# A change to a kernel

A Trainium2 kernel in raw Bass. Each change is traced through the code before it is run; then its result is given, and at the end why.

## The inputs

From the reference program:

~~~python
D_MODEL = 1024
BATCH = 1
SEQ = 2048
DEPTH = 1
DEC_BATCH = 8
DEC_SEQ = 8
PAST_LEN = 4096
PAGE_SIZE = 128
GLA_HEADS = 8
GLA_DK = 32
GLA_DV = 64
GLA_LOW_RANK = 16
GLA_GATE_NORM = 16.0
GLA_CHUNK = 64
SWA_HEADS = 8
SWA_KV_HEADS = 2
SWA_DIM = 64
WINDOW = 128
SWA_BLOCK = 128
MIX_WIDTH = GLA_HEADS * GLA_DV + SWA_HEADS * SWA_DIM
D_FF = -(-8 * D_MODEL // (3 * 256)) * 256
PLE_DIM = 256
EPS = 1e-6
IN_SPLITS = (GLA_HEADS * GLA_DK, GLA_HEADS * GLA_DK, GLA_HEADS * GLA_DV, GLA_HEADS * GLA_DV,
             GLA_LOW_RANK, SWA_HEADS * SWA_DIM, SWA_KV_HEADS * SWA_DIM, SWA_KV_HEADS * SWA_DIM)
D_IN = sum(IN_SPLITS)
kernel_name = "hymba_gla_swa_sink_alibi_decode_step"
_drawn_inputs = setup_inputs
def setup_inputs(seed: int = 0) -> dict:
    key = jax.random.key(seed)
    ks = jax.random.split(key, 24)
    f32 = jnp.float32
    def nrm(k, shape, scale):
        return jax.random.normal(k, shape, f32) * scale
    def gain(k, n):
        return 1.0 + 0.05 * jax.random.normal(k, (DEPTH, n), f32)
    w_buf = min(WINDOW, PAST_LEN)
    return {
        "x_prompt": nrm(ks[0], (BATCH, SEQ, D_MODEL), 1.0),
        "x_sample": nrm(ks[1], (DEC_BATCH, DEC_SEQ, D_MODEL), 1.0),
        "p_prompt": nrm(ks[2], (DEPTH, BATCH, SEQ, PLE_DIM), 1.0),
        "p_sample": nrm(ks[3], (DEPTH, DEC_BATCH, DEC_SEQ, PLE_DIM), 1.0),
        "state_gla": nrm(ks[4], (DEPTH, DEC_BATCH, GLA_HEADS, GLA_DK, GLA_DV), 0.5),
        "cache_swa_k": nrm(ks[5], (DEPTH, DEC_BATCH, w_buf, SWA_KV_HEADS, SWA_DIM), 1.0),
        "cache_swa_v": nrm(ks[6], (DEPTH, DEC_BATCH, w_buf, SWA_KV_HEADS, SWA_DIM), 1.0),
        "w_pre_mix": gain(ks[7], D_MODEL),
        "w_in": nrm(ks[8], (DEPTH, D_MODEL, D_IN), D_MODEL ** -0.5),
        "gla_gate_up": nrm(ks[9], (DEPTH, GLA_LOW_RANK, GLA_HEADS * GLA_DK), GLA_LOW_RANK ** -0.5),
        "gla_gate_b": nrm(ks[10], (DEPTH, GLA_HEADS * GLA_DK), 0.1),
        "gla_norm_w": gain(ks[11], GLA_DV),
        "swa_sinks": nrm(ks[12], (DEPTH, SWA_HEADS), 1.0),
        "w_out": nrm(ks[13], (DEPTH, MIX_WIDTH, D_MODEL), MIX_WIDTH ** -0.5),
        "w_post_mix": gain(ks[14], D_MODEL),
        "w_pre_ffn": gain(ks[15], D_MODEL),
        "w_gate": nrm(ks[16], (DEPTH, D_MODEL, D_FF), D_MODEL ** -0.5),
        "w_up": nrm(ks[17], (DEPTH, D_MODEL, D_FF), D_MODEL ** -0.5),
        "w_down": nrm(ks[18], (DEPTH, D_FF, D_MODEL), D_FF ** -0.5),
        "w_post_ffn": gain(ks[19], D_MODEL),
        "w_ple_gate": nrm(ks[20], (DEPTH, D_MODEL, D_MODEL), D_MODEL ** -0.5),
        "w_ple_proj": nrm(ks[21], (DEPTH, PLE_DIM, D_MODEL), PLE_DIM ** -0.5),
    }
def setup_inputs(seed=0):
    import zlib
    import numpy as np
    out = dict(_drawn_inputs(seed))
    spreads = {}
    factors = {'swa_sinks': 2.744}
    for name, (base, spread) in spreads.items():
        noise = np.random.default_rng([zlib.crc32(name.encode()), seed]).standard_normal(out[name].shape)
        drawn = base * np.exp(spread * noise) if base else spread * noise
        out[name] = __import__('jax').numpy.asarray(drawn.astype(out[name].dtype))
    for name, factor in factors.items():
        out[name] = (out[name] * factor).astype(out[name].dtype)
    return out
~~~

## The kernel

This version passes the check below. Parts that the changes do not touch are left out, as marked.

~~~python
from contextlib import ExitStack
import numpy as np
import concourse.bass as bass
from concourse import mybir
f32 = mybir.dt.float32
f32r = mybir.dt.float32r
u32 = mybir.dt.uint32
ACT = mybir.ActivationFunctionType
ALU = mybir.AluOpType
AX = mybir.AxisListType
P = 128
D_MODEL, SEQ, DEC_BATCH, DEC_SEQ, PLE_DIM, D_FF = 1024, 2048, 8, 8, 256, 2816
HEADS, DK, DV, LOW_RANK, KV_HEADS, SWA_DIM, WINDOW = 8, 32, 64, 16, 2, 64, 128
GATE_NORM, EPS = 16.0, 1e-6
CHUNKS = 4
LR_COLS, LR_SETS = 32, 4
PT = SEQ // CHUNKS
TILES = PT // P
NT = CHUNKS * TILES
DB = 2
NS = DEC_BATCH // DB
DT = DB * DEC_SEQ
SAMPLE = DEC_BATCH * DEC_SEQ
WIDE = PT + SAMPLE
HW = WIDE // 2
KM = D_MODEL // P
# ... lines 27 to 34 left out
ZQ, ZK, ZV, ZSQ, ZSK, ZSV, ZG, ZN = 0, 2, 4, 8, 12, 13, 14, 16
# ... lines 36 to 40 left out
def width(c):
    return WIDE if wide(c) else PT
# ... lines 43 to 45 left out
        self.kind, self.c, self.w, self.groups = kind, c, w, groups
# ... lines 47 to 73 left out
N_W = W_PLE + len(PLE_ORDER)
# ... lines 75 to 101 left out
UNITS, FIRST, BOUNDS = [], {}, {}
for _ph in PHASES:
    FIRST[_ph] = len(UNITS)
    UNITS += phase_units(*_ph)
# ... lines 106 to 114 stand in the diff
NG = G0[-1]
GROUP = {(_u.kind, _u.c, _m) + ((_u.groups[0][1][0][0] // 4,) if _u.kind == "dn" else ()): G0[_n] + _i
         for _n, _u in enumerate(UNITS) for _i, (_m, _) in enumerate(_u.groups)}
def done(n):
    return G0[n + 1]
def phase_done(kind, c):
    return G0[BOUNDS[(kind, c)][1]]
# ... lines 122 to 130 left out
for _n, _u in enumerate(UNITS):
    _b = 0
    for _i, (_m, _ks) in enumerate(_u.groups):
        _b += len(_ks)
        _at = PART0[_n] + (_b * PARTS[_n] - 1) // 8 + 1
        EVICT[_at].append((_n, _i))
    if _u.kind == "u":
        _f = _u.groups[0][0]
        _wait = 0
        if _f % 4 == 0 and _f:
            _wait = sum(1 for x in FFN if x[0] == "dn" and x[1] == _f // 4 - 1)
# ... lines 142 to 147 stand in the diff
for _n in range(NU):
    _free = [0, 1] if any(RAW[max(_n - 1, 0):_n + 5]) else [0, 1, 2]
    _s = min(_free, key=lambda s: -1 if _last[s] is None else _last[s])
    SLOT.append(_s)
    BEFORE.append(_last[_s])
    _last[_s] = _n
RAW_IN = [sum(1 for _m in range(_n + 1) if RAW[_m] and SLOT[_m] == SLOT[_n]) for _n in range(NU)]
STORES = RAW_IN
CACHED_IN = [sum(1 for _m in range(_n + 1) if not RAW[_m] and SLOT[_m] == SLOT[_n]) for _n in range(NU)]
FIRST_USE = {}
for _n, _u in enumerate(UNITS):
    FIRST_USE.setdefault(_u.w, _n)
LOADS = [[] for _ in range(NU)]
for _n in range(2, NU):
# ... lines 162 to 166 left out
    else:
        _at = max(_n - 3, 0 if BEFORE[_n] is None else BEFORE[_n] + 1)
        if SLOT[_n] == 2:
            _at = max(_at, max(m for m in range(_n) if RAW[m]))
        assert _at <= _n - 1
    LOADS[max(_at, 0)].append(_n)
NORMS = ["X0", "X1", "X2", "M0", "F0", "P0", "M1", "X3", "F1", "P1", "M2", "F2", "P2", "M3", "F3", "P3"]
# ... lines 174 to 179 stand in the diff
    p = part_of(kind, c, i)
    assert p <= NPART
    BESIDE[p].append(step)
def norm_steps(kind, c, name, sq, mean, nm, per=2, sp=None):
# ... lines 184 to 191 stand in the diff
        if sp is True:
            beside(kind, c, nm + i // per, "sp", name, ks)
# ... lines 194 to 196 left out
    norm_steps(kind, c, name, None, 11, 14, sp=True)
# ... lines 198 to 200 left out
def tile_steps(kind, c, first, stride, tiles, gap=14):
    last = 0
    for i, t in enumerate(tiles):
        n = 16 if t < NT else 10
        off = gap * min(i, TILES) + 8 * max(0, i - TILES)
        for s in range(n):
            last = first + int((off + s) * stride)
            beside(kind, c, last, "tile", t, s)
    return last
def chunk_tiles(c):
# ... lines 211 to 217 stand in the diff
def gate_steps(kind, c, first, of):
    for s in range(9):
# ... lines 220 to 298 left out
        self.sem, self.a, self.b = sem, a, b
# ... lines 300 to 303 left out
def build(nc, A, O):
    ctx = ExitStack()
    with ctx:
        def sb(name, shape, dt=f32):
            return ctx.enter_context(nc.sbuf_tensor(name, shape, dt))
        def sem(name):
            return ctx.enter_context(nc.semaphore(name))
        wh = [sb(f"wh{s}", [P, KM * P], f32r) for s in range(2)]
        wl = [sb(f"wl{s}", [P, KM * P], f32r) for s in range(2)]
# ... lines 313 to 320 stand in the diff
        lev_mask = sb("lev_mask", [P, LEVELS, P // 2], u32)
        keep = sb("keep", [P, WIDE])
        dist = sb("dist", [P, 2, 2, P])
        bias_dec = sb("bias_dec", [P, P + DT])
        sinks = sb("sinks", [P, HEADS])
# ... lines 326 to 332 stand in the diff
        Sd = sb("Sd", [P, DB, 2, 4 * DV])
# ... lines 334 to 351 left out
        def put(region, offset, name, shape, dt=f32, over=0):
            n = int(np.prod(shape[1:])) * 4
            assert offset + n <= SZ[region] + over, (name, offset + n, SZ[region])
            return nc.alloc_sbuf_tensor_at(name, shape, dt, offset=start[region] + offset)
# ... lines 356 to 409 left out
        scd = put("R", sc_at, "scd", [P, P + DT])
        ptd = put("R", sc_at + 1024, "ptd", [P, 2 * P])
        ktok2 = put("R", sc_at + 4096, "ktok2", [P, DB, 2 * P])
        assert r.used <= 2 * w_
        h = Scratch()
        HP = [PT, SAMPLE]
# ... lines 416 to 423 stand in the diff
        ogd = [nc.dram_tensor(f"ogd{c}", [P, 4, width(c)], f32).ap() for c in range(CHUNKS)]
        whd = nc.dram_tensor("whd", [N_W, P, KM * P], f32).ap()
        wld = nc.dram_tensor("wld", [N_W, P, KM * P], f32).ap()
        hd = [nc.dram_tensor(f"hd{c}", [P, KM, width(c)], f32).ap() for c in range(CHUNKS)]
# ... lines 428 to 431 left out
        def banks(b, c, part=slice(0, P)):
            return ps[part, b:b + 2, 0:HW] if wide(c) else ps[part, b, :]
        def halves(c):
            return [(i, slice(i * HW, i * HW + HW)) for i in range(2)] if wide(c) else [(0, slice(0, PT))]
# ... lines 436 to 479 left out
        def key_bank(hf, g):
            return ps[:, g, :] if hf else ps[:, 4 + 2 * g, :]
        def update_at(t, b, q):
            n = 2 * DV * b + DV * q
            return ps[:, 2 if t < NT else 6, n:n + DV]
        def lane(ap, n):
            return ap.rearrange("p (n a) -> p n a", a=1)
        first_in, consts_in, consts_set = sem("first_in"), sem("consts_in"), sem("consts_set")
# ... lines 488 to 494 stand in the diff
        x_in = [sem(f"x_in{k}") for k in range(KM)]
# ... lines 496 to 498 left out
        g_out = [sem(f"g_out{q}") for q in range(2)]
# ... lines 500 to 505 stand in the diff
        a_sig, a_gh, v_gl = sem("a_sig"), sem("a_gh"), sem("v_gl")
# ... lines 507 to 509 left out
        h_sq, h_tanh, h_mean, h_guess, h_gg, h_newt, h_o = (sem("h_sq"), sem("h_tanh"), sem("h_mean"), sem("h_guess"),
# ... lines 511 to 548 left out
        def sq_at(name, k):
            return NORMS.index(name) * KM + k + 1
        def ss_at(name, k):
            return NORMS.index(name) * (KM - 1) + k
# ... lines 553 to 573 left out
        H_O = {c: 4 * (max(i for i, x in enumerate(H_ORD) if x[0] == c) + 1) for c in range(CHUNKS)}
        SPLIT_FREE = {"X0": 0, "X1": 0, "O0": phase_done("z", 1), "X2": phase_done("z", 0), "F0": phase_done("out", 0),
                      "O1": GROUP[("u", 0, KF - 1)] + 1, "P0": phase_done("z", 2), "X3": phase_done("ple", 0),
                      "F1": phase_done("out", 1), "O2": GROUP[("u", 1, KF - 1)] + 1, "P1": phase_done("z", 3),
# ... lines 578 to 584 stand in the diff
                 (pair_mask[:], A["pair_mask"]),
                 (lev_mask[:, :, :], A["lev_mask"]), (keep[:], A["keep"]),
# ... lines 587 to 590 left out
        def _(sp):
            def load_weights(n):
                s, before = SLOT[n], BEFORE[n]
                if RAW[n]:
# ... lines 595 to 600 left out
                    sp.dma_start(w_raw[s][:], A["w"][UNITS[n].w, :, :]).then_inc(w_in[s], 16)
                    return
                if before is not None:
                    sp.wait_ge(gd, done(before))
                    if RAW[before]:
                        sp.wait_ge(w_out[s], 32 * STORES[before])
                if s == 2:
                    split = [m for m in range(n) if RAW[m]][-1]
# ... lines 609 to 616 stand in the diff
                sp.dma_start(whd[UNITS[n].w, :, :], wh[s][:].bitcast(f32)).then_inc(w_out[s], 16)
                sp.wait_ge(w_lod, RAW_NO[n] + 1)
                sp.dma_start(wld[UNITS[n].w, :, :], wl[s][:].bitcast(f32)).then_inc(w_out[s], 16)
# ... lines 620 to 676 left out
            def evict(n, i):
                u = UNITS[n]
                m, g = u.groups[i][0], G0[n] + i
                if u.kind == "z":
                    src = zst[m % 4]
                    sp.wait_ge(*evicted(g))
                    if m >= ZG:
                        sp.dma_start(ogd[u.c][:, m - ZG, :], src[:, 0:width(u.c)]).then_inc(z_out[m % 4], 16)
                        return
                    sp.dma_start(zd[:, m, u.c * PT:(u.c + 1) * PT], src[:, 0:PT]).then_inc(z_out[m % 4], 16)
                    if wide(u.c):
                        sp.dma_start(zds[:, m, :], src[:, PT:WIDE]).then_inc(z_out[m % 4], 16)
# ... lines 689 to 726 left out
            def step(what, *a):
# ... lines 728 to 745 left out
                elif what == "gate" and a[1] in (6, 8):
# ... lines 747 to 749 left out
                    sp.dma_start(zd[:, ZG + q, c * PT:(c + 1) * PT], ga[q][:, 0:PT]).then_inc(g_out[q], 16)
                    if wide(c):
                        sp.dma_start(zds[:, ZG + q, :], ga[q][:, PT:WIDE]).then_inc(g_out[q], 16)
                elif what == "nm" and a[0][0] == "M":
                    name, ks = a
                    c = int(name[1])
                    for k in ks:
                        sp.wait_ge(v_res, add_at(name, k))
                        sp.dma_start(hd[c][:, k, :], mixO[:, k, 0:width(c)]).then_inc(h_out[k], 16)
# ... lines 759 to 799 left out
        def _(gp):
# ... lines 801 to 887 left out
            gp.wait_ge(consts_set, N_SET)
# ... lines 889 to 894 left out
        def _(act):
# ... lines 896 to 902 left out
            def split(n):
# ... lines 904 to 909 left out
                A_(wh[s][:], w_raw[s][:], ACT.Copy).then_inc(w_hi, 1)
            def evict(n, i):
# ... lines 912 to 916 left out
                if u.kind == "z":
# ... lines 918 to 920 left out
                    A_(flat(zst[m % 4][:, 0:width(c)], c), acc(g, c), ACT.Copy, scale=scale).then_inc(ev[g % 2], 1)
                elif u.kind == "out":
                    A_(flat(mixO[:, m, 0:width(c)], c), acc(g, c), ACT.Copy).then_inc(ev[g % 2], 1)
                elif u.kind == "g":
# ... lines 925 to 927 left out
                    A_(flat(ta[:, 0:width(c)], c), acc(g, c), ACT.Tanh, scale=0.5).then_inc(a_sig, 1)
                elif u.kind == "dn":
                    if (16 * KM * c if not wide(c) else 0) > 0:
                        act.wait_ge(y_out, 16 * KM * c if not wide(c) else 0)
                    A_(flat(mF(c, m), c), acc(g, c), ACT.Copy).then_inc(ev[g % 2], 1)
                elif u.kind == "proj":
# ... lines 934 to 938 left out
                    A_(flat(dst, c), acc(g, c), ACT.Copy).then_inc(ev[g % 2], 1)
                elif u.kind == "ple":
# ... lines 941 to 943 left out
                    A_(flat(ta[:, 0:width(c)], c), acc(g, c), ACT.Tanh, scale=0.5).then_inc(ev[g % 2], 1)
            def m_block(u):
                return u.groups[0][1][0][0] // 4
            def late(c, f):
# ... lines 948 to 957 left out
                A_(dst[:, f % 4, :], tb[:, 0:width(c)], ACT.Copy, scale=0.5).then_inc(a_gh, 1)
# ... lines 959 to 968 left out
            def squares(name, ks):
                i = NORMS.index(name)
                n = width(int(name[1]))
                for k in ks:
# ... lines 973 to 975 left out
                            act.wait_ge(v_newt, 3 * i)
# ... lines 977 to 982 stand in the diff
                table(LOGS)
                act.wait_ge(t_mean, i + 1)
                A_(flat(ssq[:, 0:n], c), banks(0, c), ACT.Ln, bias=cols[:, C_EPS:C_EPS + 1]).then_inc(a_guess, 1)
                act.wait_ge(a_guess, 2 * i + 1)
                wait_applied(name)
                A_(rs[:, 0:n], ssq[:, 0:n], ACT.Exp, scale=-0.5).then_inc(a_guess, 1)
# ... lines 989 to 992 left out
            def large(name, ks):
                kind, c = name[0], int(name[1])
                hi = split_at(name)[0]
                for k in ks:
                    if kind in "XF":
                        act.wait_ge(v_nm, NORMS.index(name) * KM + k + 1)
# ... lines 999 to 1028 left out
            def head(c, part, s):
# ... lines 1030 to 1032 left out
                if s == 1:
# ... lines 1034 to 1037 left out
                        act.wait_ge(a_o.sem, a_o.at(t, 1))
                        act.wait_ge(v_put.sem, v_put.at(t, 2 * (L if t < NT else LD)))
# ... lines 1040 to 1051 stand in the diff
                        act.wait_ge(h_mean, 2 * i + jj + 1)
                        A_(hu[part][:, js, :], head_mean(part, jj), ACT.Ln, bias=cols[:, C_EPS:C_EPS + 1]
                           ).then_inc(h_guess, 1)
                    for jj in range(2):
                        js = slice(2 * jj, 2 * jj + 2)
                        act.wait_ge(h_guess, 4 * i + jj + 1)
                        A_(hrs[part][:, js, :], hu[part][:, js, :], ACT.Exp, scale=-0.5).then_inc(h_guess, 1)
# ... lines 1059 to 1077 left out
            def diagonal(t):
# ... lines 1079 to 1082 left out
                A_(dsb[0:w, :], ps[0:w, 3, P:P + HEADS], ACT.Copy).then_inc(a_sv.sem, 1)
                if t_pv.at(t, 0) > 0:
                    act.wait_ge(t_pv.sem, t_pv.at(t, 0))
                A_((vsp[t % 2] if t < NT else vdn)[0:w, :], ps[0:w, 3, 0:P], ACT.Copy).then_inc(a_sv.sem, 1)
            def values(t):
                w = tw(t)
                act.wait_ge(t_vt.sem, t_vt.at(t, 1))
                if t_o.at(t, 0) > 0:
                    act.wait_ge(t_o.sem, t_o.at(t, 0))
                A_(vtok[0:w, :], ps[0:w, 2, :], ACT.Copy).then_inc(a_vt.sem, 1)
            def by_token(t):
                w = tw(t)
                act.wait_ge(t_kt.sem, t_kt.at(t, 1))
                if t < NT:
                    A_(ktok[:], ps[:, 3, 0:2 * P], ACT.Copy).then_inc(a_kt.sem, 1)
                else:
                    A_(ktok2[0:w, :, :].rearrange("p b n -> p (b n)"), ps[0:w, 6, :], ACT.Copy).then_inc(a_kt.sem, 1)
# ... lines 1100 to 1115 left out
            def by_key(t, hf):
                act.wait_ge(t_pt.sem, t_pt.at(t, hf + 1))
                for g in range(2):
                    A_(pt[hf][:, g, :], key_bank(hf, g), ACT.Copy).then_inc(a_pt.sem, 1)
# ... lines 1120 to 1124 left out
            def out_window(t):
                act.wait_ge(t_pv.sem, t_pv.at(t, 1))
                for b, r_ in spans(t):
                    n = 4 * (r_.stop - r_.start)
                    o = tokens(t).start
                    A_(mixO[:, 4:8, o + r_.start:o + r_.stop],
                       ps[:, 2, n * b:n * b + n].rearrange("p (m i) -> p m i", m=4), ACT.Copy).then_inc(a_pv.sem, 1)
# ... lines 1132 to 1160 left out
            def sample_tile(t, s):
                j = t - NT
                if s == 0:
# ... lines 1164 to 1166 left out
                    A_(sqd[:, :].rearrange("p (b m i) -> p m b i", b=DB, m=4),
                       zs(t, ZSQ, ZSQ + 4).rearrange("p m (b i) -> p m b i", b=DB), ACT.Copy).then_inc(a_q.sem, 1)
# ... lines 1169 to 1184 left out
                elif s == 5:
                    by_token(t)
                    act.wait_ge(v_den.sem, v_den.at(t, 2))
                    A_(scd[:], scd[:], ACT.Copy, scale=st_dec[:, 7:8]).then_inc(a_norm.sem, 1)
                elif s == 7:
                    act.wait_ge(t_pt.sem, t_pt.at(t, 1))
                    A_(ptd[:, 0:P], ps[:, 4, 0:P], ACT.Copy).then_inc(a_pt.sem, 1)
                    A_(ptd[0:DT, P:2 * P], ps[0:DT, 4, P:2 * P], ACT.Copy).then_inc(a_pt.sem, 1)
                elif s == 9:
                    out_gla(t)
                    out_window(t)
# ... lines 1196 to 1201 stand in the diff
                    large(*a)
                elif what == "gate":
                    gate(*a)
                elif what == "head":
                    head(*a)
                elif what == "tile":
                    (prompt_tile if a[0] < NT else sample_tile)(*a)
                elif what == "psplit":
# ... lines 1210 to 1213 left out
                    A_(dst, src, ACT.Copy).then_inc(p_hi, 1)
            table(LOGS)
            act.wait_ge(first_in, 16 * len(first_loads))
            act.wait_ge(consts_set, N_SET)
# ... lines 1218 to 1233 left out
        def _(dve):
# ... lines 1235 to 1271 left out
            def late(c, f):
                w = width(c)
                dve.wait_ge(a_gh, c * KF + f + 1)
                hi, lo = (gh3, gl3) if wide(c) else (gh, gl)
                V.scalar_tensor_tensor(lo[:, f % 4, :], tb[:, 0:w], 0.5, hi[:, f % 4, :].bitcast(f32), ALU.mult,
                                       ALU.subtract).then_inc(v_gl, 1)
            def add_squares(name, ks):
                n = width(int(name[1]))
                for k in ks:
                    if k == 0:
                        continue
                    dve.wait_ge(a_sq, sq_at(name, k))
# ... lines 1284 to 1289 stand in the diff
                u = ssq[:, 0:n]
                dve.wait_ge(a_guess, 2 * i + 2)
# ... lines 1292 to 1297 left out
            def apply(name, ks):
# ... lines 1299 to 1308 left out
                if kind in "MP":
                    for k in ks:
                        src = norm_src(name, k)
                        dve.wait_ge(r_in[k], 16 * (ADDS.index(name) + 1))
                        dve.wait_ge(v_nm, i * KM + k + 1)
                        V.tensor_tensor(src, src, residual(name, k), ALU.add).then_inc(v_res, 1)
            def small(name, ks):
                kind, c = name[0], int(name[1])
                hi, lo = split_at(name)
                for k in ks:
# ... lines 1319 to 1322 left out
                    V.tensor_tensor(lo[:, k, :], src, hi[:, k, :].bitcast(f32), ALU.subtract).then_inc(a_lo, 1)
            def gate(c, s):
                n = width(c)
                def pre(q):
                    dve.wait_ge(t_gate, 2 * c + q + 1)
# ... lines 1328 to 1333 stand in the diff
                                    ).then_inc(v_ga, 1)
# ... lines 1335 to 1337 left out
                def sums(q):
                    dve.wait_ge(a_ga, 4 * c + 2 * q + 2)
                    V.scalar_tensor_tensor(gb[q][:, 0:n], ga[q][:, 0:n], 0.0, gb[q][:, 0:n], ALU.min, ALU.subtract
# ... lines 1341 to 1351 left out
            def head(c, part, s):
                i = H_ORD.index((c, part))
                mix = mixO[:, :, PT:WIDE] if part else mixO[:, :, 0:PT]
# ... lines 1355 to 1380 stand in the diff
            def masked_queries(t):
# ... lines 1382 to 1427 left out
            def maxima(t):
# ... lines 1429 to 1437 left out
                V.tensor_tensor(st[:, 4, :], sinks[:], st[:, 2, :], ALU.subtract).then_inc(v_max.sem, 1)
# ... lines 1439 to 1490 left out
            def sample_tile(t, s):
# ... lines 1492 to 1496 left out
                elif s == 2:
# ... lines 1498 to 1502 left out
                    V.tensor_tensor(scd[:], ps[:, 4, 0:P + DT], bias_dec[:], ALU.add).then_inc(v_sc.sem, 1)
# ... lines 1504 to 1509 left out
                    V.tensor_tensor(st_dec[:, 2:3], sink_dec[:], st_dec[:, 5:6], ALU.subtract).then_inc(v_max.sem, 1)
# ... lines 1511 to 1518 left out
                    update(t)
# ... lines 1520 to 1525 stand in the diff
                    apply(*a)
                elif what == "sp":
                    small(*a)
                elif what == "gate":
                    gate(*a)
                elif what == "head":
# ... lines 1532 to 1534 left out
                elif what == "psplit":
                    c, = a
                    dve.wait_ge(p_hi, c + 1)
                    if wide(c):
                        src, hi, lo = p_raw3[:, :, :], ph3[:, :, :], pl3[:, :, :]
                    else:
                        src, hi, lo = p_raw[:, :, :], ph[:, :, :], pl[:, :, :]
                    V.tensor_tensor(lo, src, hi.bitcast(f32), ALU.subtract).then_inc(p_lo, 1)
            for b in zeroed:
                V.memset(b[(slice(None),) * len(b.shape)], 0.0).then_inc(consts_set, 1)
            dve.wait_ge(first_in, 16 * len(first_loads))
# ... lines 1546 to 1551 stand in the diff
            split(1)
            newton("X0")
            for k in range(KM + 1):
                if k < KM:
                    apply("X0", [k])
                if k:
                    small("X0", [k - 1])
# ... lines 1559 to 1569 left out
        def _(pe):
            MM, TR = nc.tensor.matmul, nc.tensor.transpose
# ... lines 1572 to 1589 left out
            def by_part(n, part, first):
                u, g = UNITS[n], G0[n]
                ks = u.groups[0][1]
                todo = [(x, k, blk) for x in range(3) for k, blk in ks]
                if part == 0 and g >= 2:
                    pe.wait_ge(*evicted(g - 2))
                for y in range(24 * part // PARTS[n], 24 * (part + 1) // PARTS[n]):
# ... lines 1597 to 1602 stand in the diff
                        pe.wait_ge(a_lo, split_val(operand_name(u), k))
                    mm = products(n, g, k, blk, (x,), y == 0, y == 23)
                    if y == 23:
                        mm.then_inc(gd, 1)
            def pair(n, part):
                if part == 0:
                    for m in (n, n + 1):
# ... lines 1610 to 1616 stand in the diff
                for b in range(8 * part // total, 8 * (part + 1) // total):
                    k, blk = UNITS[n].groups[0][1][b]
                    pe.wait_ge(a_lo, split_val(operand_name(UNITS[n]), k))
# ... lines 1620 to 1623 left out
            def dense(n, part):
                u = UNITS[n]
                first = n in FIRST.values() or (u.kind == "ple" and UNITS[n - 1].kind == "proj")
                lo_, hi_ = 8 * part // PARTS[n], 8 * (part + 1) // PARTS[n]
                xh, xl = operand(u)
                if n in PAIRED or n - 1 in PAIRED:
                    pair(n if n in PAIRED else n - 1, part if n in PAIRED else PARTS[n - 1] + part)
# ... lines 1631 to 1637 stand in the diff
                        pe.wait_ge(w_lod, RAW_NO[n] + 1)
                if n in BY_PART:
                    by_part(n, part, first)
                    return
                for b in range(lo_, hi_):
# ... lines 1643 to 1656 left out
                    for x, (ww, xx) in enumerate(((wh, xh), (wh, xl), (wl, xh))):
                        for hh, r_ in halves(u.c):
                            out = ps[:, 4 + 2 * (g % 2) + hh, 0:HW] if wide(u.c) else ps[:, 5 + 2 * (g % 2), :]
                            last = MM(out, ww[SLOT[n]][:, w_], xx[:, kk, r_], start=(j == 0 and x == 0),
                                      stop=(j == len(ks) - 1 and x == 2))
                    if j == len(ks) - 1:
# ... lines 1663 to 1671 stand in the diff
                    hi, lo = split_at(f"X{c}")
                    b = 2 if wide(c) else 4
# ... lines 1674 to 1676 left out
                    for hh, r_ in halves(c):
                        for n in range(KM // LR_SETS):
                            for x, part in enumerate((hi, lo)):
                                for j in range(LR_SETS):
                                    k = n * LR_SETS + j
                                    last = MM(ps[LR_COLS * j:LR_COLS * (j + 1), b + hh, 0:r_.stop - r_.start],
                                              w_lr[:, k, :], part[:, k, r_].bitcast(f32), start=(n == 0 and x == 0),
                                              stop=(n == KM // LR_SETS - 1 and x == 1))
                    last.then_inc(t_lr, 1)
                if s in (2, 4):
# ... lines 1687 to 1691 left out
                    for hh, r_ in halves(c):
                        last = MM(ps[:, b + hh, 0:r_.stop - r_.start], gate_up[:, q * P:(q + 1) * P],
                                  ta[:, r_], start=True, stop=True)
                    last.then_inc(t_gate, 1)
# ... lines 1696 to 1712 stand in the diff
                i, w = level_index(t, l), tw(t)
# ... lines 1714 to 1722 left out
                for q in range(2):
                    for r_ in range(2):
                        last = MM(level_bank(r_, l, w)[:, q * 2 * rt:(q + 1) * 2 * rt].rearrange("p (h i) -> p h i", h=2),
                                  kd[i % 4][rows(r_), q, 0:w], qd[i % 4][rows(r_), q, :, 0:rt], start=True, stop=True)
                last.then_inc(t_lev.sem, 1)
            def prompt_scores(t, rnd):
# ... lines 1729 to 1741 left out
                for m in (2 * rnd, 2 * rnd + 1):
                    for g in range(2):
                        last = MM(score_bank(m, g), zt[t % 2][rows(g), ZSQ + m, :], kw[t % 2][rows(g), :, :],
                                  start=True, stop=True)
                last.then_inc(t_sc.sem, 1)
            def first_groups(t):
                return (phase_done("z", 3) - 1, phase_done("z", 3) - 2) if t // TILES == 2 else ()
            def diagonal(t):
# ... lines 1750 to 1754 left out
                for q in range(2):
                    last = MM(ps[0:w, 3, P:P + HEADS].rearrange("p (r q h) -> p q r h", r=2, q=2)[:, q, :, :],
                              qk[:, q, 0:w], head_mask[:].rearrange("p (r h) -> p r h", r=2), start=True, stop=True)
                last.then_inc(t_sv.sem, 1)
            def values(t):
                w = tw(t)
                if a_pv.at(t, 0) > 0:
                    pe.wait_ge(a_pv.sem, a_pv.at(t, 0))
                for j in range(4):
                    last = TR(ps[0:w, 2, j * P:(j + 1) * P], zs(t, ZV + j, ZV + j + 1)[:, 0, :], ident[:])
                last.then_inc(t_vt.sem, 1)
            def by_token(t):
# ... lines 1767 to 1772 left out
                for b, _ in spans(t):
                    for q in range(2):
                        last = TR(ps[0:w, 3 if t < NT else 6, (2 * b + q) * P:(2 * b + q + 1) * P],
                                  ke[:, q, :] if t < NT else ke2[:, b, q, :], ident[:])
                last.then_inc(t_kt.sem, 1)
            def update(t):
# ... lines 1779 to 1783 left out
                for b, _ in spans(t):
                    for q in range(2):
                        for hh in range(4):
                            at, k_ = q * P + DK * hh, 4 * q + hh
                            lhs = ktok[:, at:at + DK] if t < NT else ktok2[0:w, b, at:at + DK]
                            last = MM(update_at(t, b, q)[DK * hh:DK * hh + DK, :], lhs,
                                      vtok[0:w, k_ * DV:(k_ + 1) * DV], start=True, stop=True)
                    last.then_inc(t_u.sem, 1)
            def by_key(t, hf):
                if hf == 0:
                    pe.wait_ge(a_norm.sem, a_norm.at(t, HEADS))
                for g in range(2):
                    for m in range(4):
                        last = TR(key_bank(hf, g)[:, m * P:(m + 1) * P], sc[:, hf, m, g, :], ident[:])
                last.then_inc(t_pt.sem, 1)
            def out_gla(t):
# ... lines 1800 to 1816 left out
                for j in range(4):
                    out = ps[:, 0, j * w:(j + 1) * w]
                    for hh in range(2):
                        hd_ = 2 * j + hh
                        last = MM(out[DV * hh:DV * hh + DV, :], vtok[0:w, hd_ * DV:(hd_ + 1) * DV],
                                  A_t[0:w, head_at(j, hh), 0:w], start=False,
                                  stop=(j == 3))
                last.then_inc(t_o.sem, 1)
            def out_window(t):
# ... lines 1826 to 1828 left out
                for hf in range(2):
                    for g in range(2):
                        last = MM(ps[rows(g), 2, :], v_[hf][:, rows(g)], pt[hf][:, g, :], start=(hf == 0),
                                  stop=(hf == 1))
                last.then_inc(t_pv.sem, 1)
# ... lines 1834 to 1858 left out
            def sample_tile(t, s):
                if s == 1:
# ... lines 1861 to 1863 left out
                    for b in range(DB):
                        for g in range(2):
                            i = 32 * (2 * b + g)
                            last = MM(ps[i:i + 32, 4, 0:P + DT], sqd[:, 32 * b:32 * b + 32], kdec[:, b, g, :],
# ... lines 1868 to 1880 left out
                elif s == 8:
                    out_gla(t)
                    pe.wait_ge(a_pt.sem, a_pt.at(t, 2))
                    for b in range(DB):
                        out = ps[:, 2, 32 * b:32 * b + 32]
                        for g in range(2):
                            i = 32 * (2 * b + g)
                            MM(out[rows(g), :], vdec[:, b, rows(g)], ptd[:, i:i + 32], start=True, stop=False)
                            last = MM(out[rows(g), :], vdn[0:DT, rows(g)], ptd[0:DT, P + i:P + i + 32], start=False,
# ... lines 1890 to 1909 left out
    part = np.arange(P)
# ... lines 1911 to 2036 left out
~~~

## The check

Each version is built for the chip and then run in the instruction-level simulator with its race detector on. The run must end, and the outputs must be finite and agree with the reference within bounds. A version can fail by a data race, a semaphore race, a deadlock, NaN or inf, wrong values, a read of memory that it has not written, or a refusal by the build. The simulator fills memory that was never written with NaN and refuses most reads of bytes that still belong to an earlier tile.

## Change 1, to the kernel above

~~~diff
--- before.py
+++ after.py
@@ -106,9 +106,6 @@
     BOUNDS[_ph] = (FIRST[_ph], len(UNITS))
 NU = len(UNITS)
 PAIRED = [FIRST[("z", 0)], FIRST[("ple", 3)] + 2]
-BY_PART = {_n for _n in range(NU) if len(UNITS[_n].groups) == 1
-           and (any(BOUNDS[_ph][0] <= _n < BOUNDS[_ph][1] for _ph in (("z", 0), ("z", 1))) or _n in FIRST.values())
-           and _n not in PAIRED and _n - 1 not in PAIRED}
 G0 = [0]
 for _u in UNITS:
     G0.append(G0[-1] + len(_u.groups))
@@ -142,6 +139,11 @@
         LATE[PART0[_n + 1 + _wait]].append((_u.c, _f))
 RAW = [any(FIRST[ph] <= _n < BOUNDS[ph][1] for ph in (("z", 0), ("out", 0), ("ffn", 0), ("ple", 0)))
        for _n in range(NU)]
+def _u_kind(n):
+    return UNITS[n].kind, UNITS[n].c
+BY_PART = {_n for _n in range(NU) if len(UNITS[_n].groups) == 1
+           and (RAW[_n] or _u_kind(_n) in (("z", 1), ("z", 2)) or _n in FIRST.values())
+           and _n not in PAIRED and _n - 1 not in PAIRED}
 RAW_NO = [sum(RAW[:_n]) for _n in range(NU)]
 SLOT, BEFORE, COUNT = [], [], []
 _last = {0: None, 1: None, 2: None}
@@ -174,6 +176,7 @@
 SPLITS = ["X0", "X1", "O0", "X2", "F0", "O1", "P0", "X3", "F1", "O2", "P1", "F2", "O3", "P2", "F3", "P3"]
 IN_D = {"X0", "X2", "P0", "X3", "P1", "P2"}
 READER = {"X": "z", "O": "out", "F": "g", "P": "ple"}
+TWO_PASS = [n for n in NORMS if n not in ("X0", "P3")]
 ADDS = ["M0", "P0", "M1", "P1", "M2", "P2", "M3", "P3"]
 BESIDE = [[] for _ in range(NPART + 1)]
 def beside(kind, c, i, *step):
@@ -184,8 +187,8 @@
     if sq is not None:
         for i in range(2):
             beside(kind, c, sq + i, "sq", name, list(range(4 * i, 4 * i + 4)))
-    for i, s in enumerate(("mean", "ln", "newt")):
-        beside(kind, c, mean + i, s, name)
+    for i, s in enumerate(("halve", "mean", "ln", "newt") if name in TWO_PASS else ("mean", "ln", "newt")):
+        beside(kind, c, mean + i - (name in TWO_PASS and mean > 0), s, name)
     for i in range(0, KM, per):
         ks = list(range(i, i + per))
         beside(kind, c, nm + i // per, "nm", name, ks)
@@ -211,7 +214,7 @@
     return list(range(c * TILES, c * TILES + TILES)) + (list(range(NT, NT + NS)) if wide(c) else [])
 def head_steps(kind, c, first, of):
     for part in range(2 if wide(of) else 1):
-        for s in range(9):
+        for s in range(10):
             beside(kind, c, first, "head", of, part, s)
             first += 1
     return first
@@ -313,8 +316,11 @@
         w_lr = sb("w_lr", [P, KM, LR_COLS])
         gate_up = sb("gate_up", [P, 2 * P])
         cols = sb("cols", [P, N_COLS])
+        mean_at = -(-nc.sbuf_base // 32) * 32
         mean_w = sb("mean_w", [P, P])
         head_w = sb("head_w", [P, P])
+        mean_r, head_r = [nc.alloc_sbuf_tensor_at(f"mean_r{s}", [P, P], f32r, offset=mean_at + s * P * 4)
+                          for s in range(2)]
         ident = sb("ident", [P, P])
         head_mask = sb("head_mask", [P, 4])
         pair_mask = sb("pair_mask", [P, 2])
@@ -326,7 +332,9 @@
         sink_dec = sb("sink_dec", [P, 1])
         ta = sb("ta", [P, WIDE])
         tb = sb("tb", [P, WIDE])
+        sq_at = -(-nc.sbuf_base // 32) * 32
         sq = [sb(f"sq{s}", [P, WIDE]) for s in range(2)]
+        sp_ = [nc.alloc_sbuf_tensor_at(f"ssq_part{s}", [P, WIDE], f32r, offset=sq_at + s * WIDE * 4) for s in range(2)]
         ssq = sb("ssq", [P, WIDE])
         rs = sb("rs", [P, WIDE])
         S = sb("S", [P, 2, 4 * DV])
@@ -416,8 +424,12 @@
         og = [h(f"og{i}", [P, 4, n]) for i, n in enumerate(HP)]
         tj = [h(f"tj{i}", [P, 4, n]) for i, n in enumerate(HP)]
         hsq = [h(f"hsq{i}", [P, 4, n]) for i, n in enumerate(HP)]
+        hrs_at = h.used
         hrs = [h(f"hrs{i}", [P, 4, n]) for i, n in enumerate(HP)]
+        hu_at = h.used
         hu = [h(f"hu{i}", [P, 4, n]) for i, n in enumerate(HP)]
+        h_parts = [[put("R", o + 4 * 4 * PT * i, f"h_part{x}{i}", [P, 4, n], f32r) for i, n in enumerate(HP)]
+                   for x, o in enumerate((hrs_at, hu_at))]
         ps = ctx.enter_context(nc.psum_tensor("ps", [P, 8, 512], f32))
         zd = nc.dram_tensor("zd", [P, ZN, SEQ], f32).ap()
         zds = nc.dram_tensor("zds", [P, ZN, SAMPLE], f32).ap()
@@ -488,7 +500,8 @@
         w_in = [sem(f"w_in{s}") for s in range(2)]
         w_hi, w_lod = sem("w_hi"), sem("w_lod")
         w_out = [sem(f"w_out{s}") for s in range(2)]
-        w_parts = [sem(f"w_parts{s}") for s in range(3)]
+        w_large = [sem(f"w_large{s}") for s in range(3)]
+        w_small = [sem(f"w_small{s}") for s in range(3)]
         gd = sem("group_done")
         ev = [sem(f"evicted{s}") for s in range(2)]
         x_first = [sem(f"x_first{k}") for k in range(KM)]
@@ -500,6 +513,7 @@
         zt_in = [sem(f"zt_in{s}") for s in range(2)]
         og_in, p_in, y_out = sem("og_in"), sem("p_in"), sem("y_out")
         kd_in, sv_in, s_out, last_out = sem("kd_in"), sem("sv_in"), sem("s_out"), sem("last_out")
+        a_sh, v_sl, h_hi, h_lo = sem("a_sh"), sem("v_sl"), sem("h_hi"), sem("h_lo")
         a_sq, v_ss, t_mean, a_guess, v_newt = sem("a_sq"), sem("v_ss"), sem("t_mean"), sem("a_guess"), sem("v_newt")
         v_nm, v_res, a_hi, a_lo = sem("v_nm"), sem("v_res"), sem("a_hi"), sem("a_lo")
         p_hi, p_lo = sem("p_hi"), sem("p_lo")
@@ -578,7 +592,7 @@
                       "F2": phase_done("out", 2), "O3": GROUP[("u", 2, KF - 1)] + 1, "P2": phase_done("ple", 1),
                       "F3": phase_done("out", 3), "P3": GROUP[("u", 3, KF - 1)] + 1}
         zeroed = [S, Sd, Sc, kdec, vsp[0], vsp[1], ke2]
-        N_SET = len(zeroed) + 2
+        N_SET = len(zeroed) + 3
         first_loads = [(cols[:], A["cols"]), (mean_w[:], A["mean_w"]), (w_lr[:, :, :].rearrange("p k r -> p (k r)"), A["w_lr"]),
                        (gate_up[:], A["gate_up"])]
         loads = [(head_w[:], A["head_w"]), (ident[:], A["ident"]), (head_mask[:], A["head_mask"]),
@@ -609,8 +623,8 @@
                     sp.wait_ge(w_lod, RAW_NO[split] + 1)
                 first = FIRST_USE[UNITS[n].w]
                 sp.wait_ge(w_out[SLOT[first]], 32 * STORES[first])
-                sp.dma_start(wh[s][:].bitcast(f32), whd[UNITS[n].w, :, :]).then_inc(w_parts[s], 16)
-                sp.dma_start(wl[s][:].bitcast(f32), wld[UNITS[n].w, :, :]).then_inc(w_parts[s], 16)
+                sp.dma_start(wh[s][:].bitcast(f32), whd[UNITS[n].w, :, :]).then_inc(w_large[s], 16)
+                sp.dma_start(wl[s][:].bitcast(f32), wld[UNITS[n].w, :, :]).then_inc(w_small[s], 16)
             def store_weights(n):
                 s = SLOT[n]
                 sp.wait_ge(w_hi, RAW_NO[n] + 1)
@@ -977,6 +991,10 @@
                     if k >= 3:
                         act.wait_ge(v_ss, ss_at(name, k - 2))
                     A_((sq[k % 2] if k else ssq)[:, 0:n], norm_src(name, k), ACT.Square).then_inc(a_sq, 1)
+            def halve(name):
+                n = width(int(name[1]))
+                act.wait_ge(v_ss, ss_at(name, KM - 1))
+                A_(sp_[0][:, 0:n], ssq[:, 0:n], ACT.Copy).then_inc(a_sh, 1)
             def root(name):
                 i, c = NORMS.index(name), int(name[1])
                 n = width(c)
@@ -1040,12 +1058,16 @@
                     for jj in range(2):
                         js = slice(2 * jj, 2 * jj + 2)
                         A_(hsq[part][:, js, :], mix[:, js, :], ACT.Square).then_inc(h_sq, 1)
+                    for jj in range(2):
+                        js = slice(2 * jj, 2 * jj + 2)
+                        act.wait_ge(h_sq, 2 * i + jj + 1)
+                        A_(h_parts[0][part][:, js, :], hsq[part][:, js, :], ACT.Copy).then_inc(h_hi, 1)
                     table(TANHS)
                     act.wait_ge(og_in, 16 * (i + 1))
                     for jj in range(2):
                         js = slice(2 * jj, 2 * jj + 2)
                         A_(tj[part][:, js, :], og[part][:, js, :], ACT.Tanh, scale=0.5).then_inc(h_tanh, 1)
-                if s == 3:
+                if s == 4:
                     table(LOGS)
                     for jj in range(2):
                         js = slice(2 * jj, 2 * jj + 2)
@@ -1196,6 +1218,8 @@
             def step(what, *a):
                 if what == "sq":
                     squares(*a)
+                elif what == "halve":
+                    halve(*a)
                 elif what == "ln":
                     root(*a)
                 elif what == "sp":
@@ -1284,6 +1308,11 @@
                     if k >= 2:
                         dve.wait_ge(v_ss, ss_at(name, k - 1))
                     V.tensor_tensor(ssq[:, 0:n], ssq[:, 0:n], sq[k % 2][:, 0:n], ALU.add).then_inc(v_ss, 1)
+            def halve(name):
+                n = width(int(name[1]))
+                dve.wait_ge(a_sh, TWO_PASS.index(name) + 1)
+                V.tensor_tensor(sp_[1][:, 0:n], ssq[:, 0:n], sp_[0][:, 0:n].bitcast(f32), ALU.subtract
+                                ).then_inc(v_sl, 1)
             def newton(name):
                 i, c = NORMS.index(name), int(name[1])
                 n = width(c)
@@ -1328,6 +1357,7 @@
                     b = 2 if wide(c) else 6 - 2 * q
                     if c == 0 and q == 0:
                         dve.wait_ge(consts_in, 16 * len(loads))
+                        V.tensor_copy(head_r[:], head_w[:]).then_inc(consts_set, 1)
                     if c:
                         dve.wait_ge(g_out[q], G_VAL[c - 1])
                     V.tensor_scalar(flat(ga[q][:, 0:n], c), banks(b, c), cols[:, C_GB + q:C_GB + q + 1], None, ALU.add
@@ -1355,26 +1385,31 @@
                 t_, r_, u_, o_ = tj[part], hrs[part], hu[part], og[part]
                 for jj in range(2):
                     js = slice(2 * jj, 2 * jj + 2)
-                    if s == 2:
+                    if s == 1:
+                        dve.wait_ge(h_hi, 2 * i + jj + 1)
+                        V.tensor_tensor(h_parts[1][part][:, js, :], hsq[part][:, js, :],
+                                        h_parts[0][part][:, js, :].bitcast(f32), ALU.subtract
+                                        ).then_inc(h_lo, 1)
+                    elif s == 2:
                         dve.wait_ge(h_tanh, 2 * i + jj + 1)
                         V.scalar_tensor_tensor(t_[:, js, :], t_[:, js, :], 1.0, o_[:, js, :], ALU.add, ALU.mult
                                                ).then_inc(h_gg, 1)
-                    elif s == 4:
+                    elif s == 5:
                         dve.wait_ge(h_guess, 4 * i + 2 + jj + 1)
                         V.tensor_tensor(u_[:, js, :], r_[:, js, :], r_[:, js, :], ALU.mult).then_inc(h_newt, 1)
-                    elif s == 5:
+                    elif s == 6:
                         dve.wait_ge(h_newt, 6 * i + jj + 1)
                         V.scalar_tensor_tensor(u_[:, js, :], head_mean(part, jj), cols[:, C_EPS:C_EPS + 1], u_[:, js, :],
                                                ALU.add, ALU.mult).then_inc(h_newt, 1)
-                    elif s == 6:
+                    elif s == 7:
                         dve.wait_ge(h_newt, 6 * i + 2 + jj + 1)
                         V.scalar_tensor_tensor(r_[:, js, :], u_[:, js, :], -3.0, r_[:, js, :], ALU.add, ALU.mult
                                                ).then_inc(h_newt, 1)
-                    elif s == 7:
+                    elif s == 8:
                         dve.wait_ge(h_newt, 6 * i + 4 + jj + 1)
                         dve.wait_ge(h_gg, 2 * i + jj + 1)
                         V.tensor_tensor(r_[:, js, :], r_[:, js, :], t_[:, js, :], ALU.mult).then_inc(h_o, 1)
-                    elif s == 8:
+                    elif s == 9:
                         dve.wait_ge(h_o, 4 * i + jj + 1)
                         V.scalar_tensor_tensor(mix[:, js, :], mix[:, js, :], cols[:, C_HN:C_HN + 1], r_[:, js, :],
                                                ALU.mult, ALU.mult).then_inc(h_o, 1)
@@ -1520,6 +1555,8 @@
             def step(what, *a):
                 if what == "sq":
                     add_squares(*a)
+                elif what == "halve":
+                    halve(*a)
                 elif what == "newt":
                     newton(*a)
                 elif what == "nm":
@@ -1546,6 +1583,7 @@
             V.tensor_scalar(cols[:, 0:4 * KM], cols[:, 0:4 * KM], -0.5, None, ALU.mult).then_inc(consts_set, 1)
             V.tensor_scalar(cols[:, C_HN:C_HN + 1], cols[:, C_HN:C_HN + 1], -0.25, None, ALU.mult
                             ).then_inc(consts_set, 1)
+            V.tensor_copy(mean_r[:], mean_w[:]).then_inc(consts_set, 1)
             dve.wait_ge(consts_set, N_SET)
             add_squares("X0", range(KM))
             split(0)
@@ -1597,6 +1635,8 @@
                     x, k, blk = todo[y]
                     if y == 16 and RAW[n]:
                         pe.wait_ge(w_lod, RAW_NO[n] + 1)
+                    elif y == 16:
+                        pe.wait_ge(w_small[SLOT[n]], 16 * CACHED_IN[n])
                     if first and x == 0:
                         pe.wait_ge(a_hi, split_val(operand_name(u), k))
                     elif first and x == 1:
@@ -1610,7 +1650,8 @@
                         if RAW[m]:
                             pe.wait_ge(w_lod, RAW_NO[m] + 1)
                         else:
-                            pe.wait_ge(w_parts[SLOT[m]], 32 * CACHED_IN[m])
+                            pe.wait_ge(w_large[SLOT[m]], 16 * CACHED_IN[m])
+                            pe.wait_ge(w_small[SLOT[m]], 16 * CACHED_IN[m])
                         if G0[m] >= 2:
                             pe.wait_ge(*evicted(G0[m] - 2))
                 total = PARTS[n] + PARTS[n + 1]
@@ -1631,7 +1672,9 @@
                     return
                 if part == 0:
                     if not RAW[n]:
-                        pe.wait_ge(w_parts[SLOT[n]], 32 * CACHED_IN[n])
+                        pe.wait_ge(w_large[SLOT[n]], 16 * CACHED_IN[n])
+                        if n not in BY_PART:
+                            pe.wait_ge(w_small[SLOT[n]], 16 * CACHED_IN[n])
                     elif n in BY_PART:
                         pe.wait_ge(w_hi, RAW_NO[n] + 1)
                     else:
@@ -1663,9 +1706,16 @@
                         last.then_inc(gd, 1)
             def mean(name):
                 c = int(name[1])
-                pe.wait_ge(v_ss, ss_at(name, KM - 1))
-                for hh, r_ in halves(c):
-                    last = MM(ps[:, hh, 0:r_.stop - r_.start], mean_w[:], ssq[:, r_], start=True, stop=True)
+                if name in TWO_PASS:
+                    pe.wait_ge(v_sl, TWO_PASS.index(name) + 1)
+                    for hh, r_ in halves(c):
+                        for x in range(2):
+                            last = MM(ps[:, hh, 0:r_.stop - r_.start], mean_r[:], sp_[x][:, r_],
+                                      start=(x == 0), stop=(x == 1))
+                else:
+                    pe.wait_ge(v_ss, ss_at(name, KM - 1))
+                    for hh, r_ in halves(c):
+                        last = MM(ps[:, hh, 0:r_.stop - r_.start], mean_w[:], ssq[:, r_], start=True, stop=True)
                 last.then_inc(t_mean, 1)
             def gate(c, s):
                 if s == 0:
@@ -1696,17 +1746,21 @@
             def head(c, part, s):
                 if s != 2:
                     return
+                hi, lo = h_parts[0][part], h_parts[1][part]
                 i = H_ORD.index((c, part))
                 n = HP[part]
                 t = chunk_tiles(c)[-1]
                 for j in range(4):
-                    pe.wait_ge(h_sq, 2 * i + j // 2 + 1)
+                    if i == 0 and j == 0:
+                        pe.wait_ge(consts_set, N_SET + 1)
+                    pe.wait_ge(h_lo, 2 * i + j // 2 + 1)
                     if part == 0 and j == 0:
                         pe.wait_ge(a_pv.sem, a_pv.at(t, 1 if t < NT else DB))
                     if part == 1 and j == 0:
                         pe.wait_ge(h_newt, 6 * (i - 1) + 4)
                     out = ps[:, j, :] if part == 0 else ps[:, j // 2, (j % 2) * SAMPLE:(j % 2 + 1) * SAMPLE]
-                    last = MM(out, head_w[:], hsq[part][:, j, :], start=True, stop=True)
+                    MM(out, head_r[:], hi[:, j, :], start=True, stop=False)
+                    last = MM(out, head_r[:], lo[:, j, :], start=False, stop=True)
                     if j % 2:
                         last.then_inc(h_mean, 1)
             def level(t, l):
~~~

### Trace

1. The hunks, in order.
 - `BY_PART` moves below `RAW` and takes every single-group unit outside the `PAIRED` pairs that is RAW, in z1 or z2, or first of a phase.
 - `TWO_PASS` is NORMS without X0 and P3, and `norm_steps` gains a "halve" step.
 - `head_steps` goes from 9 to 10 steps.
 - `mean_r`/`head_r` (f32r) alias `mean_w`/`head_w`; `sp_[0..1]` alias `sq[0..1]`; `h_parts` alias `hrs` and `hu`.
 - `w_parts` splits into `w_large` and `w_small`. New semaphores are `a_sh, v_sl, h_hi, h_lo`. `N_SET` goes up by 1.
 - ACT: `halve`, hi parts in head s==1, Ln/Exp at s==4.
 - DVE: `halve`, the `head_r` copy, lo parts at head s==1, later stages shifted by one, the `mean_r` copy.
 - PE: split weight waits, a two-pass mean in banks 0-1, a two-pass head mean.

2. Aliases by address. `mean_at` is the base rounded to 32; `mean_w` and `head_w` are 512 bytes each and `mean_r{s}` stands at `mean_at + s*512`. WIDE is 576, so an `sq` is 2304 bytes, a multiple of 32, and `sq_at + s*2304` matches. `sq_at` is rebound later by `def sq_at(name, k)`, but the list that uses the integer is built at once, so the rebinding does no harm. `hrs[0]` is 4*512*4 = 8192 bytes and the offset for i=1 is `4*4*PT` = 8192, so it matches. The body of `Scratch` is left out; `put("R", ...)` agrees with it if h starts at R's base.

3. Constants. The DVE waits `first_in`, then `V.tensor_copy(mean_r[:], mean_w[:])` rewrites the same bytes in place, then it waits N_SET. Printed increments: 7 memsets + 2 tensor_scalars + 1 copy = 10 = `len(zeroed) + 3`. Can `head_r`'s increment stand in for one of the ten? It is issued after the DVE's own wait on N_SET, so it is always the eleventh. Its source is loaded: `dve.wait_ge(consts_in, 16 * len(loads))` precedes it. PE waits `N_SET + 1` before its first head matmul. X0's mean reads `mean_w` after `v_ss`, which the DVE raises only after the N_SET wait.

4. Two-pass mean, say M0. Squares k=1..7 go to sq[1],sq[0],...,sq[1]. ACT `halve` waits `ss_at(name, 7)`, so all seven adds have read sq[0] and sq[1]; it writes sp_[0] and raises `a_sh`. The DVE waits `TWO_PASS.index + 1`, reads ssq and sp_[0], and writes sp_[1]. PE waits `v_sl`, which carries `a_sh` with it. Both operands are f32r, written as f32r by ACT and DVE; the output is fp32 in banks 0 and 1, 288 columns when wide, with start on x=0 and stop on x=1 per bank. X1 is the first index 0, F3 the last, index 13, in NORMS order.

5. Does the next norm's square into sq[1] overtake PE's read? The printed `act.wait_ge(v_newt, 3 * i)` in `squares` (its condition is left out) follows the previous newton, which follows `a_guess`, which follows `t_mean`. ACT's Ln into ssq also waits `t_mean`, which comes after the DVE's read of ssq through `v_sl`. Both are ordered.

6. Schedule of `halve`. With mean = 11: halve at 10, mean 11, ln 12, newt 13, nm 14, so the three old steps stay. Squares are appended before halve within a part, so mean >= sq + 2 suffices. With mean 0 the later steps slip by one. The callers' other arguments are left out, and nothing printed shows an inversion.

7. Head. ACT s==1 writes hsq, waits `h_sq` 2i+jj+1, then writes hi in hrs. DVE s==1 waits `h_hi` 2i+jj+1 and writes lo in hu. PE s==2 waits `h_lo` 2i+j//2+1: for i=0, j=0,1 wait 1 and j=2,3 wait 2. Does ACT's Ln into hu at s==4 strike lo while PE reads it? It waits `h_mean` 2i+jj+1, raised by the lo matmul of j=1 or j=3, and slices 0:2 and 2:4 match. Exp into hrs follows on ACT. In part 1, two columns of blocks share a bank, but each pair of matmuls finishes its sum before the next start.

8. hrs is now written at s==1, earlier than before. Are older readers done? The previous head's reads end at `h_o`; `H_O` exists for the O splits, which lie between heads, though the line that waits it is left out. Tile scratch in R: ACT waits `a_o.at(t, 1)` and `v_put`, and ACT's own `out_window` has waited `t_pv`. PE matmuls complete in program order, by the Trainium skill's page on TensorE, so earlier `ktok` reads lie behind those. The layout of R above hsq is left out, so a small doubt stays.

9. The shifted DVE stages 5..9 keep their counts: h_newt 6i, 6i+2, 6i+4, h_o 4i. PE's part 1 wait `6*(i-1)+4` is still reached at s==6, after both of the DVE's reads of `head_mean` for part 0.

10. Weights. Each load raises `w_large[s]` by 16 and `w_small[s]` by 16. A slot's next load waits `done(before)`, whose group waited both: `dense`, `pair`, and `by_part` at y==16. So one load per semaphore is in flight, and the counts 16*CACHED_IN are unambiguous.

11. BY_PART's growth. `by_part` walks 24 products, which needs 8 blocks in the group; z, out, g, u and ple have KM = 8. A dn unit's key takes blocks of four f and proj contracts 256, two blocks; these look multi-group and stay out, though `phase_units` is left out. Evictions: `evicted(g - 2)` is waited at part 0. The x=0 products need of the weights only `w_hi` (RAW) or `w_large`, x=2 begins at y=16, after `w_lod` or `w_small`. Is a deadlock new? The ple unit after proj in chunk 0 now needs `a_lo` of k=7 by y=15 instead of by its last block; the steps that raise it are placed in lines left out. Other new members are not first and carry no operand wait.

12. Values. hi + lo keeps about fp32 precision, and in-place rounding leaves `mean_w` unchanged if its entries are powers of two, as 1/1024 and 1/64 are. P3 still reads it as fp32.

13. Nothing printed fails. The riskiest new access is ACT's early write of hi into `hrs`, and the DVE's of lo into `hu`; the later overwrite is closed by `act.wait_ge(h_mean, 2 * i + jj + 1)`, and the earlier readers by the waits at s==1. Remaining doubt is hidden step placement and R's layout. The forecast is a pass.

Verdict before the run: it passes the check (chance of passing: 75 in 100).

### Result

The version read memory that it had not written, or went out of bounds.

~~~text
RuntimeError: Attempt to read data for sbuf tensor mean_w (id: 13) accessed memory that's potentially conflicting with
  - mean_r0_49 (line 322, 
~~~

## Trying a fix

The message refuses a read of `mean_w` because its bytes conflict with `mean_r0`, the alias that the change allocates at `mean_at`; the list of conflicts is cut after it. `V.tensor_copy(mean_r[:], mean_w[:])` rewrites all 512 bytes per partition under the name `mean_r0`. `add_squares("X0", ...)` comes after that copy, and PE waits `v_ss` before `MM(..., mean_w[:], ssq[:, r_], ...)`. So X0's mean reads bytes that now belong to `mean_r0`. P3, also outside TWO_PASS, repeats the slip. Unchanged values do not help, since ownership is refused. One tensor has to own the constant from load to last use: an f32r `mean_r`, loaded, rounded and read for fp32 through `bitcast(f32)`. `head_w` and `head_r` share the alias pattern and get the same form. The `sq` and `hrs`/`hu` aliases are rewritten under each name before being read.

~~~diff
--- before.py
+++ after.py
@@ -317,9 +317,6 @@
         gate_up = sb("gate_up", [P, 2 * P])
         cols = sb("cols", [P, N_COLS])
-        mean_at = -(-nc.sbuf_base // 32) * 32
-        mean_w = sb("mean_w", [P, P])
-        head_w = sb("head_w", [P, P])
-        mean_r, head_r = [nc.alloc_sbuf_tensor_at(f"mean_r{s}", [P, P], f32r, offset=mean_at + s * P * 4)
-                          for s in range(2)]
+        mean_r = sb("mean_r", [P, P], f32r)
+        head_r = sb("head_r", [P, P], f32r)
         ident = sb("ident", [P, P])
         head_mask = sb("head_mask", [P, 4])
@@ -594,7 +591,8 @@
         zeroed = [S, Sd, Sc, kdec, vsp[0], vsp[1], ke2]
         N_SET = len(zeroed) + 3
-        first_loads = [(cols[:], A["cols"]), (mean_w[:], A["mean_w"]), (w_lr[:, :, :].rearrange("p k r -> p (k r)"), A["w_lr"]),
+        first_loads = [(cols[:], A["cols"]), (mean_r[:].bitcast(f32), A["mean_w"]),
+                       (w_lr[:, :, :].rearrange("p k r -> p (k r)"), A["w_lr"]),
                        (gate_up[:], A["gate_up"])]
-        loads = [(head_w[:], A["head_w"]), (ident[:], A["ident"]), (head_mask[:], A["head_mask"]),
+        loads = [(head_r[:].bitcast(f32), A["head_w"]), (ident[:], A["ident"]), (head_mask[:], A["head_mask"]),
                  (pair_mask[:], A["pair_mask"]),
                  (lev_mask[:, :, :], A["lev_mask"]), (keep[:], A["keep"]),
@@ -1358,5 +1356,5 @@
                     if c == 0 and q == 0:
                         dve.wait_ge(consts_in, 16 * len(loads))
-                        V.tensor_copy(head_r[:], head_w[:]).then_inc(consts_set, 1)
+                        V.tensor_copy(head_r[:], head_r[:].bitcast(f32)).then_inc(consts_set, 1)
                     if c:
                         dve.wait_ge(g_out[q], G_VAL[c - 1])
@@ -1584,5 +1582,5 @@
             V.tensor_scalar(cols[:, C_HN:C_HN + 1], cols[:, C_HN:C_HN + 1], -0.25, None, ALU.mult
                             ).then_inc(consts_set, 1)
-            V.tensor_copy(mean_r[:], mean_w[:]).then_inc(consts_set, 1)
+            V.tensor_copy(mean_r[:], mean_r[:].bitcast(f32)).then_inc(consts_set, 1)
             dve.wait_ge(consts_set, N_SET)
             add_squares("X0", range(KM))
@@ -1716,5 +1714,6 @@
                     pe.wait_ge(v_ss, ss_at(name, KM - 1))
                     for hh, r_ in halves(c):
-                        last = MM(ps[:, hh, 0:r_.stop - r_.start], mean_w[:], ssq[:, r_], start=True, stop=True)
+                        last = MM(ps[:, hh, 0:r_.stop - r_.start], mean_r[:].bitcast(f32), ssq[:, r_],
+                                  start=True, stop=True)
                 last.then_inc(t_mean, 1)
             def gate(c, s):
~~~

With one tensor per constant, no read crosses names, and the DMA and fp32 matmul use bitcast forms the kernel already uses for `wh` and split operands. Space and semaphore counts stay the same. The new risk is a left-out line that still names `mean_w` or `head_w`. The early refusal may also have hidden a fault in the later head scratch, weight waits or step placement, whose lines are partly unseen. Chance of passing: 73 in 100.

The patched version was refused by the build.

~~~text
DOES NOT COMPILE: [INTERNAL_ERROR] [NCC_INLA001] Unhandled exception with message: === BIR verification failed ===
Reason: Instruction output is consumed by FP32r matmult I-11862 but is not rounded to FP32r
Instruction: I-135
Opcode: DMACopy
Instruction Source: (DMACopy: I-135)Source Kernel "kernel:"File "kernel.py",line 790
Output index: 0
Argument AP:
Access Pattern: [[128,128],[1,128]]
Offset: 0
Memory Location: {mean_r}@SB<0,35104>(128x512)#Internal DebugInfo: <mean_r||[128, 128]>
[cut]
~~~

### A second try, on top of the first

The first cause is not contradicted, but the build stopped before any read was checked, and the patch fell short of a build rule. Memory location `mean_r` is written by I-135, a DMACopy in fp32, and I-11862, an FP32r matmul, consumes it. The in-place `tensor_copy` afterwards does not clear that DMA for the verifier. The first try brought this in with `mean_r[:].bitcast(f32)` as load destination; `head_r` has the same slip. Loading and rounding therefore need different locations, without an alias. `rs` holds 576 columns and no printed line writes it before X0's root, which lies behind `t_mean`. Both matrices can arrive there with `first_loads` and be rounded at the start, so `N_SET` becomes `len(zeroed) + 4` and PE's wait becomes `N_SET`.

~~~diff
--- before.py
+++ after.py
@@ -590,9 +590,9 @@
                       "F3": phase_done("out", 3), "P3": GROUP[("u", 3, KF - 1)] + 1}
         zeroed = [S, Sd, Sc, kdec, vsp[0], vsp[1], ke2]
-        N_SET = len(zeroed) + 3
-        first_loads = [(cols[:], A["cols"]), (mean_r[:].bitcast(f32), A["mean_w"]),
+        N_SET = len(zeroed) + 4
+        first_loads = [(cols[:], A["cols"]), (rs[:, 0:P], A["mean_w"]), (rs[:, P:2 * P], A["head_w"]),
                        (w_lr[:, :, :].rearrange("p k r -> p (k r)"), A["w_lr"]),
                        (gate_up[:], A["gate_up"])]
-        loads = [(head_r[:].bitcast(f32), A["head_w"]), (ident[:], A["ident"]), (head_mask[:], A["head_mask"]),
+        loads = [(ident[:], A["ident"]), (head_mask[:], A["head_mask"]),
                  (pair_mask[:], A["pair_mask"]),
                  (lev_mask[:, :, :], A["lev_mask"]), (keep[:], A["keep"]),
@@ -1356,5 +1356,4 @@
                     if c == 0 and q == 0:
                         dve.wait_ge(consts_in, 16 * len(loads))
-                        V.tensor_copy(head_r[:], head_r[:].bitcast(f32)).then_inc(consts_set, 1)
                     if c:
                         dve.wait_ge(g_out[q], G_VAL[c - 1])
@@ -1582,5 +1581,6 @@
             V.tensor_scalar(cols[:, C_HN:C_HN + 1], cols[:, C_HN:C_HN + 1], -0.25, None, ALU.mult
                             ).then_inc(consts_set, 1)
-            V.tensor_copy(mean_r[:], mean_r[:].bitcast(f32)).then_inc(consts_set, 1)
+            V.tensor_copy(mean_r[:], rs[:, 0:P]).then_inc(consts_set, 1)
+            V.tensor_copy(head_r[:], rs[:, P:2 * P]).then_inc(consts_set, 1)
             dve.wait_ge(consts_set, N_SET)
             add_squares("X0", range(KM))
@@ -1752,5 +1752,5 @@
                 for j in range(4):
                     if i == 0 and j == 0:
-                        pe.wait_ge(consts_set, N_SET + 1)
+                        pe.wait_ge(consts_set, N_SET)
                     pe.wait_ge(h_lo, 2 * i + j // 2 + 1)
                     if part == 0 and j == 0:
~~~

Every printed write of `mean_r` and `head_r` is now a rounding copy, and every read uses the owner's name. The count is 7 memsets, 2 scalings and 2 copies, 11 = `N_SET`. ACT's first write of `rs` follows the copies through `v_ss` and `t_mean`. The risks are a left-out early use of `rs`, left-out lines that fix the number of loads, and a fault in the new head or weight steps that the build error hid. Chance of passing: 74 in 100.

The patched version passed the check.

The run confirms that both matrices may be staged in `rs`; it was not run on a chip. For a chip the patch only quiets the check: the same values reach the same matmuls. It gives up loading `head_w` beside the first work, since `first_loads` now carries it. "One tensor has to own the constant from load to last use" is false: `rs` holds it first. "Without an alias" is too strong too: the aliased version got through the build. No run tested the `head_r` hunks alone.

## Why change 1 failed

The rule that decides the case is stated with the check: most reads of bytes that still belong to an earlier tile are refused. What counts is the name of the last writer, not the value or the order. Before the change `mean_w` was the only name of its bytes. The message excerpt does not name the instruction, but `X0` comes first in `NORMS`. The copy itself reads `mean_w` while the load is still its last writer, so by that rule it is not the refused read.

The first try met a second rule, which the build's message gives: an output that an FP32r matmul consumes must be rounded to FP32r. The fp32 load of the input `A["mean_w"]` into `mean_r` breaks it, although a rounding copy follows in place. Not every fp32 load into an f32r tensor is refused: the printed loads of `wh` from `whd`, which holds stored copies of already rounded weights, get through the build. The message does not say how the build tells the two apart.

The copy counts into `N_SET`, and the DVE waits for that before `add_squares("X0", ...)`, so the `v_ss` that PE waits on already follows the copy. On a chip the same rounded values would be read either way, so only the checker objects (not run).

The trace in hindsight. Step 3 holds the fault in plain sight. It notes that the copy "rewrites the same bytes in place" and ends with "X0's mean reads `mean_w` after `v_ss`". It tested the order and never the name. Step 12 repeats the slip with "P3 still reads it as fp32". Step 2 checked addresses and stopped there.

Step 13's "Nothing printed fails" does not hold. The closures on order and counts in steps 4, 7, 9 and 10 stand as far as the patched version shows. Step 3's count of ten belongs to the version it traced; the patched version has eleven.

To carry over. Where a change lays a second tensor name over existing bytes and writes through it, list every later read by the old name, including the branch that keeps the old path, and check which name wrote last.
